# A change to a kernel

A Trainium2 kernel in raw Bass. Each change is traced through the code before it is run; then its result is given, and at the end why.

## The inputs

From the reference program:

~~~python
D_MODEL = 1024
BATCH = 1
SEQ = 1024
DEPTH = 1
CHUNK = 64
HEAD_DIM = 64
SB_HEADS = D_MODEL // 4 // HEAD_DIM
SB_WIDTH = SB_HEADS * HEAD_DIM
SB_BLOCK = 128
LRU_WIDTH = D_MODEL // 2
LRU_BLOCKS = 8
LRU_BLOCK_DIM = LRU_WIDTH // LRU_BLOCKS
LRU_C = 8.0
CONV_WIDTH = 4
SWA_HEADS = D_MODEL // 4 // HEAD_DIM
SWA_KV_HEADS = 2
SWA_GROUP = SWA_HEADS // SWA_KV_HEADS
SWA_WIDTH = SWA_HEADS * HEAD_DIM
SWA_KV_WIDTH = SWA_KV_HEADS * HEAD_DIM
WINDOW = 128
WINDOW_CHUNKS = WINDOW // CHUNK
REL_BUCKETS = 32
REL_MAX_DIST = 128
D_MIX = SB_WIDTH + LRU_WIDTH + SWA_WIDTH
D_IN = 3 * SB_WIDTH + 2 * LRU_WIDTH + SWA_WIDTH + 2 * SWA_KV_WIDTH
D_FF = 4 * D_MODEL
EPS = 1e-6
NEG_INF = -1e30
kernel_name = "hymba_style_sb_rglru_swa_encoder"
_drawn_inputs = setup_inputs
def setup_inputs(seed: int = 0) -> dict:
    key = jax.random.key(seed)
    ks = jax.random.split(key, 20)
    f32 = jnp.float32
    L = DEPTH
    def nrm(k, shape, scale):
        return jax.random.normal(k, shape, f32) * scale
    def gain(k, shape):
        return 1.0 + 0.05 * jax.random.normal(k, shape, f32)
    a0 = jax.random.uniform(ks[10], (L, LRU_WIDTH), f32, 0.9, 0.999)
    return {
        "x": jax.random.normal(ks[0], (BATCH, SEQ, D_MODEL), f32),
        "g_pre_mix": gain(ks[1], (L, D_MODEL)),
        "w_in": nrm(ks[2], (L, D_MODEL, D_IN), D_MODEL ** -0.5),
        "conv_w": nrm(ks[3], (L, CONV_WIDTH, LRU_WIDTH), CONV_WIDTH ** -0.5),
        "conv_b": nrm(ks[4], (L, LRU_WIDTH), 0.01),
        "lru_wa": nrm(ks[5], (L, LRU_BLOCKS, LRU_BLOCK_DIM, LRU_BLOCK_DIM), LRU_BLOCK_DIM ** -0.5),
        "lru_ba": nrm(ks[6], (L, LRU_WIDTH), 0.01),
        "lru_wx": nrm(ks[7], (L, LRU_BLOCKS, LRU_BLOCK_DIM, LRU_BLOCK_DIM), LRU_BLOCK_DIM ** -0.5),
        "lru_bx": nrm(ks[8], (L, LRU_WIDTH), 0.01),
        "lru_lambda": jnp.log(a0) - jnp.log1p(-a0),
        "swa_sinks": nrm(ks[9], (L, SWA_HEADS), 0.5),
        "rel_bias": nrm(ks[11], (REL_BUCKETS, SWA_HEADS), 0.5),
        "g_group": gain(ks[12], (L, D_MIX)),
        "w_out": nrm(ks[13], (L, D_MIX, D_MODEL), D_MIX ** -0.5),
        "g_post_mix": gain(ks[14], (L, D_MODEL)),
        "g_pre_mlp": gain(ks[15], (L, D_MODEL)),
        "w_ff_in": nrm(ks[16], (L, D_MODEL, D_FF), D_MODEL ** -0.5),
        "w_ff_out": nrm(ks[17], (L, D_FF, D_MODEL), D_FF ** -0.5),
        "g_post_mlp": gain(ks[18], (L, D_MODEL)),
    }
def setup_inputs(seed=0):
    import zlib
    import numpy as np
    out = dict(_drawn_inputs(seed))
    spreads = {}
    factors = {'lru_ba': 41.591, 'lru_bx': 29.392, 'swa_sinks': 200.0}
    for name, (base, spread) in spreads.items():
        noise = np.random.default_rng([zlib.crc32(name.encode()), seed]).standard_normal(out[name].shape)
        drawn = base * np.exp(spread * noise) if base else spread * noise
        out[name] = __import__('jax').numpy.asarray(drawn.astype(out[name].dtype))
    for name, factor in factors.items():
        out[name] = (out[name] * factor).astype(out[name].dtype)
    return out
~~~

## The kernel

This version passes the check below. Parts that the changes do not touch are left out, as marked.

~~~python
import math
from contextlib import ExitStack
import numpy as np
import concourse.bass as bass
from concourse import mybir
F32 = mybir.dt.float32
F32R = mybir.dt.float32r
U32 = mybir.dt.uint32
ALU = mybir.AluOpType
ACT = mybir.ActivationFunctionType
AX_X = mybir.AxisListType.X
P = 128
BANK = 512
S = 1024
D = 1024
HEAD = 64
CHUNK = 64
DFF = 4 * D
# ... lines 19 to 27 left out
TOK = S // P
# ... lines 29 to 36 left out
CHUNK_FF = 1024
STAGES = 2 * DFF // CHUNK_FF
PRODUCTS = 7
P1, P2, P6, P5, P7, P3, P4 = range(PRODUCTS)
FRESH = (P1, P2, P5)
A_SLOTS, B_SLOTS = 3, 4
COLUMNS = {"g_pre_mix": KD, "g_pre_mlp": KD, "g_group": KD, "conv_w": CONV_WIDTH * LRU_TILES,
# ... lines 44 to 54 left out
def encoder_layer(nc, x, w_in, lru_wa, lru_wx, swa_sinks, rel_bias, w_out, g_post_mix, w_ff_in,
# ... lines 56 to 58 left out
    with ExitStack() as ctx:
        K = 1024
        base = (nc.sbuf_base + 31) // 32 * 32
        ACT_AT, W_AT, STAGE_AT, Y_AT, X_AT, WORK_AT, CONST_AT = (
# ... lines 63 to 65 left out
        def at(name, shape, offset, dt=F32):
            return nc.alloc_sbuf_tensor_at(name, shape, dt, offset=offset)
# ... lines 68 to 71 left out
        def sem(name):
            return ctx.enter_context(nc.semaphore(name))
# ... lines 74 to 80 left out
        sb_r = (at("sb_r0", [P, S], ACT_AT + 32 * K), at("sb_r1", [P, S], ACT_AT + 36 * K),
                at("sb_r2", [P, S], X_AT + 32 * K))
        sb_mask = at("sb_mask", [P, S], X_AT + 36 * K)
# ... lines 84 to 90 left out
        ut = (at("ut0", [P, KD, BANK], X_AT + 16 * K), at("ut1", [P, KD, BANK], ACT_AT + 48 * K))
        h_back = (at("h_back0", [P, 4, D], X_AT + 16 * K), at("h_back1", [P, 4, D], ACT_AT + 48 * K))
        a_sum = at("a_sum", [P, 4, BANK], W_AT)
        junk_late = at("junk_late", [P, D], W_AT)
        b_op = at("b_op", [P, B_SLOTS, 2, 2, BANK], W_AT + 8 * K, F32R)
        a_op = at("a_op", [P, A_SLOTS, 2, 2, BANK], ACT_AT, F32R)
        wq21 = at("wq21", [P, 4, BANK], X_AT)
        wq12 = at("wq12", [P, 4, BANK], X_AT + 8 * K)
        wq22 = at("wq22", [P, 4, BANK], ACT_AT + 32 * K)
        w_sum = at("w_sum", [P, 4, BANK], ACT_AT + 40 * K)
        wq11 = at("wq11", [P, 4, BANK], X_AT + 32 * K)
        w_hi = at("w_hi", [P, 2, 2048], W_AT, F32R)
        w_lo = at("w_lo", [P, 2, 2048], W_AT + 16 * K, F32R)
        stage = at("stage", [P, 2, 1024], STAGE_AT)
        y = at("y", [P, TOK, D], Y_AT)
        xr = at("xr", [P, 10, S], X_AT)
        f_hi = at("f_hi", [P, OUT_K, S], X_AT, F32R)
# ... lines 108 to 114 stand in the diff
                      at("out_gained3", [P, 2, D], ACT_AT + 32 * K))
        work = at("work", [P, 6, S], WORK_AT)
        ident = const("ident", P)
        ones = const("ones", 1)
        rs_row = const("rs_row", S)
        bias_band = const("bias_band", 2 * P)
        columns_c = const("columns_c", sum(COLUMNS.values()))
        first = [sum(list(COLUMNS.values())[:i]) for i in range(len(COLUMNS))]
        g_pre_mix_c, g_pre_mlp_c, g_group_c, conv_w_c, conv_b_c, ba_c, bx_c, lam_c = (
            columns_c[:, at:at + width] for at, width in zip(first, COLUMNS.values()))
# ... lines 125 to 132 left out
        sumsq_b = const("sumsq_b", TOK)
# ... lines 134 to 148 left out
        ps = ctx.enter_context(nc.psum_tensor("ps", [P, 8, BANK], F32))
        wt_slots = (work[:, 4, :], work[:, 5, :], rs_row)
# ... lines 151 to 168 left out
        sumsq_ready, rs0_ready, rstd_ready = (
            sem("sumsq_ready"), sem("rs0_ready"), sem("rstd_ready"))
# ... lines 171 to 201 left out
        wq_loaded = [sem(f"wq_loaded{i}") for i in range(4)]
        a_hi_ready, a_lo_ready, b_hi_ready, b_lo_ready = (
            sem("a_hi_ready"), sem("a_lo_ready"), sem("b_hi_ready"), sem("b_lo_ready"))
        half_done, product_done = sem("half_done"), sem("product_done")
# ... lines 206 to 213 stand in the diff
        block = ctx.enter_context(nc.Block())
        def proj_bank(g, n, half):
            return 2 * n + half + (4 if g == 1 else 0)
        CQ, C_KV = 6, 7
# ... lines 218 to 229 left out
               work[:, 2, :], work[:, 3, :]]
        def w_slot(t, slot, kind):
            v = t[:, slot, :]
            return (v.rearrange("p (k n) -> p k n", k=KD) if kind == "in"
# ... lines 234 to 241 stand in the diff
            return 1 + max(GAINED.index((i, c)) for c in range(2))
        def gained_rows(i):
            return y_gained[(0, 1, 0, 2)[i // 2]][:, i % 2, :]
        def h_rows(i):
# ... lines 246 to 274 left out
        def slot_free(eng, g):
            if 2 <= g < N_IN + 2:
                eng.wait_ge(proj_ready, 4 * (g - 1))
            elif g >= N_IN + 2:
# ... lines 279 to 302 left out
            return WINDOW_ROWS + FILL_UNITS.index(u)
        def bank_out(n):
            return 7 if n < N_EARLY else 4 + (n - N_EARLY + 3) % 4
# ... lines 306 to 311 stand in the diff
            n, kk = divmod(half, 2)
            if kk:
                eng.wait_ge(product_done, 2 * n + 2)
            else:
                eng.wait_ge(half_done, n + 1)
        def act_reads(n):
            count = 0
            for s, i in (divmod(m, PRODUCTS) for m in range(n)):
                if i in (P1, P6, P5, P4) and (s % 2 == 0 or s == 1):
                    count += 2
            return count
        def dve_reads(n):
            count = 0
# ... lines 325 to 330 stand in the diff
            return 4 * (s // 2) + F_ORDER.index(name) + 1
        IN_SUMS = ("T2", "S2", "T3", "S3", "S4", "T4", "T1")
        SUMS = (IN_SUMS, ("T2", "S1", *IN_SUMS[1:]))
        LAST_SUMS = ("T2", "S1", "S2", "T3", "S3", "T4", "S4")
        def sum_count(s, name):
# ... lines 336 to 339 left out
            if s == 0 and name == "T2":
                return 2
            ahead = 2 + sum(len(SUMS[r % 2]) for r in range(s))
            return ahead + (SUMS[s % 2] if s < STAGES - 1 else LAST_SUMS).index(name) + 1
        @block.sync
        def _(sp):
            def half_granule(dst, src, piece, slot):
                if not (isinstance(piece, int) and piece < 2):
                    sp.wait_ge(w_lo_ready, piece - 1)
                sp.dma_start(dst, src).then_inc(stage_loaded[slot], 16)
# ... lines 350 to 422 left out
            sp.dma_start(rs_row[:, :], g_post_mix.partition_broadcast(P)).then_inc(rows_loaded, 16)
# ... lines 424 to 428 left out
            def block_of(s, i, j):
                at_chunk = CHUNK_FF * (s // 2)
                if s % 2:
                    rows, cols = at_chunk + BANK * i, BANK * j
                    w = w_ff_out[0]
                else:
                    rows, cols = BANK * i, at_chunk + BANK * j
                    w = w_ff_in[0]
                return w[rows:rows + BANK, cols:cols + BANK].rearrange("(k p) n -> p k n", p=P)
# ... lines 438 to 450 left out
            sp.dma_start(rs_row[:, :], g_post_mlp.partition_broadcast(P)).then_inc(rows_loaded, 16)
            for s in range(1, STAGES):
                sp.wait_ge(b_lo_ready, halves(s - 1, P7))
# ... lines 454 to 456 left out
                sp.wait_ge(b_lo_ready, halves(s - 1, P3))
                sp.dma_start(wq22[:, :, :], block_of(s, 1, 1)).then_inc(wq_loaded[3], 16)
                sp.wait_ge(b_lo_ready, halves(s - 1, P4))
                sp.dma_start(wq21[:, :, :], block_of(s, 1, 0)).then_inc(wq_loaded[2], 16)
            for i in range(TOK):
                sp.wait_ge(h_stored[i], 16)
            sp.wait_ge(a_lo_ready, halves(STAGES - 2, P4))
# ... lines 464 to 470 stand in the diff
                    sp.wait_ge(out_ready, FINAL.index(i) + 1)
                sp.dma_start(out[0, P * i:P * (i + 1), :], y[:, i, :]).then_inc(out_stored, 16)
            sp.wait_ge(out_stored, 16 * TOK)
        @block.gpsimd
        def _(pool):
# ... lines 476 to 480 left out
            after(nc.gpsimd.memset(ident[:, :], 0.0))
            nc.gpsimd.affine_select(out=ident[:, :], in_=ident[:, :], compare_op=ALU.not_equal,
# ... lines 483 to 492 left out
            for c in range(LRU_TILES):
# ... lines 494 to 499 left out
                after(nc.gpsimd.tensor_scalar(poly, poly, 0.044715, 1.0, ALU.mult, ALU.add))
                nc.gpsimd.tensor_tensor(poly, poly, g, ALU.mult).then_inc(gelu_poly, 1)
            def sum_squares(grp, tiles):
                pool.wait_ge(grp_sq, sum(len(x) for x in GROUPS[:grp + 1]))
                while len(tiles) > 1:
                    for a, b in zip(tiles[0::2], tiles[1::2]):
                        ins = nc.gpsimd.tensor_tensor(a, a, b, ALU.add)
# ... lines 507 to 530 left out
            for i in range(TOK - 1):
# ... lines 532 to 534 left out
                nc.gpsimd.tensor_tensor(gained_rows(i), y[:, i, :], rs_row[:, :],
                                        ALU.mult).then_inc(y_gain_done, 1)
        @block.tensor
        def _(pe):
            def three_passes(dst, stat, mov, first, last, chained=False):
                nc.tensor.matmul(dst, stat[0], mov[0], start=first, stop=False,
                                 skip_group_check=chained)
                nc.tensor.matmul(dst, stat[0], mov[1], start=False, stop=False,
                                 skip_group_check=chained)
                return nc.tensor.matmul(dst, stat[1], mov[0], start=False, stop=last,
                                        skip_group_check=chained)
            def first_granule(half):
                whi, wlo = w_slot(w_hi, 0, "in"), w_slot(w_lo, 0, "in")
                toks = slice(BANK * half, BANK * (half + 1))
                for k in range(KD):
# ... lines 550 to 552 left out
                    for n in range(2):
                        cols = slice(P * n, P * (n + 1))
                        mm = three_passes(ps[:, proj_bank(0, n, half), :],
                                          (whi[:, k, cols], wlo[:, k, cols]),
# ... lines 557 to 560 left out
            def feature_major(g, n, half):
                whi, wlo = w_slot(w_hi, g % 2, "in"), w_slot(w_lo, g % 2, "in")
                for k in range(KD):
                    cols = slice(P * n, P * (n + 1))
# ... lines 565 to 604 left out
            def group_sums(grp, bank, squares):
                pe.wait_ge(sq_summed, grp + 1)
                for i in range(TOK):
                    mm = nc.tensor.matmul(ps[:, bank, i:i + 1], squares[:, P * i:P * (i + 1)],
                                          ones[:, :], start=i == 0, stop=True,
                                          skip_group_check=True)
# ... lines 611 to 712 left out
            def scores(u):
# ... lines 714 to 721 left out
                for c in range(pieces(2 * u)):
                    cols = slice(BANK * c, min(BANK * (c + 1), keys(2 * u)))
# ... lines 724 to 805 left out
            def turn_hidden_inputs(ts):
                for t in ts:
# ... lines 808 to 811 left out
                    elif t < 8:
# ... lines 813 to 815 left out
                    for i in range(4):
                        mm = nc.tensor.transpose(ps[:, turned_bank(t), P * i:P * (i + 1)],
                                                 h_rows(4 * half + i)[:, P * k:P * (k + 1)],
                                                 ident[:, :])
                    mm.then_inc(xt_ready, 1)
            for e, (s, g) in enumerate(OUT_ORDER):
# ... lines 822 to 826 left out
                for i, k in enumerate((2, 0)):
# ... lines 828 to 830 left out
                    token_major((N_IN + g) % 2, act_hi, act_lo, s, (k, k + 1), bank_out(n + i),
                                first=k, last=k + 1).then_inc(y_ready, 1)
# ... lines 833 to 837 left out
            def half_product(s, n, kk, k, t, fresh):
                half = 2 * n + kk
                a, b = a_op[:, (half + 2) % A_SLOTS], b_op[:, (half + 3) % B_SLOTS]
                cols = slice(P * t, P * (t + 1))
                stat, mov = (a, b) if s % 2 else (b, a)
                return three_passes(ps[:, 4 * (n % 2) + t, :],
                                    (stat[:, 0, k, cols], stat[:, 1, k, cols]),
# ... lines 845 to 848 left out
            def product(s, i):
                n = PRODUCTS * s + i
                last = n == N_PRODUCTS - 1
                for kk in range(2):
                    pe.wait_ge(a_lo_ready, 2 * n + kk + 1)
                    pe.wait_ge(b_lo_ready, 2 * n + kk + 1)
                    if kk == 0 and n >= 2:
                        if act_reads(n - 1):
                            pe.wait_ge(act_evicted, act_reads(n - 1))
                        if dve_reads(n - 1):
                            pe.wait_ge(dve_evicted, dve_reads(n - 1))
                    elif n == 0 and kk == 0:
                        turns_off(pe, 3)
                    if last:
                        continue
                    for k in range(2):
                        for t in range(4):
                            if n == 0:
                                turn_hidden_inputs(TURNS_AT[kk].get(4 * k + t, ()))
                            elif n == 1 and kk == 0 and k == 0:
                                turn_off(pe, 2 * KD - 4 + t)
                            mm = half_product(s, n, kk, k, t, i in FRESH)
                            if kk == 1 and k == 1 and t % 2:
                                mm.then_inc(product_done, 1)
                    if kk == 0:
                        mm.then_inc(half_done, 1)
                if last:
                    for t in range(4):
# ... lines 877 to 879 left out
                        mm.then_inc(product_done, 1)
            for s in range(STAGES):
                for i in range(PRODUCTS):
# ... lines 883 to 901 stand in the diff
            n_step = [0]
            def after(ins):
                n_step[0] += 1
                ins.then_inc(act_step, 1)
                act.wait_ge(act_step, n_step[0])
            def round_weights(s, slot):
                nc.scalar.copy(w_hi[:, slot, 1024 * s:1024 * (s + 1)], stage[:, s, :])\
# ... lines 909 to 918 left out
            def squares(i, junk, rows=None):
                if n_squares[0]:
                    act.wait_ge(sumsq_ready, n_squares[0])
                n_squares[0] += 1
                nc.scalar.activation(junk, y[:, i, :] if rows is None else rows, ACT.Square,
                                     accum_out=sumsq[:, i:i + 1]).then_inc(sumsq_ready, 1)
            def first_rsqrt(cols, used):
                act.wait_ge(sumsq_ready, n_squares[0])
# ... lines 927 to 929 left out
                after(nc.scalar.activation(ln_var[:, cols], sumsq[:, cols], ACT.Ln,
                                           scale=1.0 / D, bias=eps_c[:, :]))
                nc.scalar.activation(rs0[:, cols], ln_var[:, cols], ACT.Exp, scale=-0.5)\
                    .then_inc(rs0_ready, 1)
            def spread_copy():
                act.wait_ge(rs_spread, 1)
                for half in range(2):
                    ins = nc.scalar.copy(rs_row[:, BANK * half:BANK * (half + 1)],
                                         ps[:, 5 + 2 * half, :])
                ins.then_inc(rs_row_ready, 1)
            def group_rsqrt(grp):
                cols = slice(TOK * grp, TOK * (grp + 1))
                act.wait_ge(grp_var, grp + 1)
                after(nc.scalar.activation(ln_var[:, cols], var[:, cols], ACT.Ln))
                nc.scalar.activation(rs0[:, cols], ln_var[:, cols], ACT.Exp, scale=-0.5)\
# ... lines 945 to 952 left out
            def round_quarter(q):
                s, odd = divmod(q, 2)
                act.wait_ge(stage_loaded[s] if odd else quarter_loaded[s], 16)
                nc.scalar.copy(w_hi[:, 0, BANK * q:BANK * (q + 1)],
# ... lines 957 to 969 left out
            nc.scalar.copy(rel_row, ps[0:4, 4, 0:REL_SPAN + 1]).then_inc(rel_copied, 1)
# ... lines 971 to 1035 left out
            def window_value_copies():
                act.wait_ge(cv_turned, 1)
                for b in range(2):
                    nc.scalar.copy(cvtok[:, 4 * b:4 * b + 4, :], ps[:, 4 + b, :]).then_inc(cv_copied, 1)
# ... lines 1040 to 1149 left out
            for n in range(2):
                nc.scalar.activation(work[:, 4 + n, :], o_t[n], ACT.Square).then_inc(grp_sq, 1)
# ... lines 1152 to 1174 left out
            def a_source(s, i, kk):
# ... lines 1176 to 1185 left out
                if i in (P1, P2, P4):
                    first = 4 * (i != P1) + 2 * kk
# ... lines 1188 to 1207 left out
            def round_a(n, kk):
                half = 2 * n + kk
                src = a_source(*divmod(n, PRODUCTS), kk)
                if half >= A_SLOTS:
                    half_read(act, half - A_SLOTS)
                nc.scalar.copy(a_op[:, (half + 2) % A_SLOTS, 0], src).then_inc(a_hi_ready, 1)
            def round_b(n, kk):
                half = 2 * n + kk
                src = b_source(*divmod(n, PRODUCTS), kk)
                if half >= B_SLOTS:
                    half_read(act, half - B_SLOTS)
                nc.scalar.copy(b_op[:, (half + 3) % B_SLOTS, 0], src).then_inc(b_hi_ready, 1)
# ... lines 1220 to 1223 left out
            def evict(n):
                s, i = divmod(n, PRODUCTS)
                if i not in (P1, P6, P5, P4) or s % 2 and s > 1:
                    return
                if s == 1 and i == P1:
                    for t in range(6, TOK):
                        act.wait_ge(h_stored[t], 16)
                if s % 2 == 0 and i == P1 and s:
                    act.wait_ge(a_lo_ready, halves(s - 1, P4))
                    act.wait_ge(sums_ready, sum_count(s - 1, "T1"))
                if s % 2 == 0 and i == P4:
                    act.wait_ge(a_lo_ready, halves(s, P7))
                for pair in range(2):
                    act.wait_ge(product_done, 2 * n + pair + 1)
                    ts = slice(2 * pair, 2 * pair + 2)
                    if s % 2:
                        first = 2 * pair + (0 if i in (P1, P6) else 4)
                        c = 0 if i in (P1, P4) else 1
                        dst = y[:, first:first + 2, BANK * c:BANK * (c + 1)]
                    else:
                        dst = {P1: f11, P6: f12, P5: f22, P4: f21}[i][:, ts, :]
                    b = 4 * (n % 2) + 2 * pair
                    if s % 2 == 0 and i == P4:
                        nc.scalar.activation(dst, ps[:, b:b + 2, :], ACT.Relu)\
                            .then_inc(act_evicted, 1)
                    else:
                        nc.scalar.copy(dst, ps[:, b:b + 2, :]).then_inc(act_evicted, 1)
                if s % 2 == 0 and i == P4:
                    act.wait_ge(act_evicted, act_reads(n + 1))
                    nc.scalar.activation(f21[:, :, :], f21[:, :, :], ACT.Square)\
                        .then_inc(f_ready, 1)
            n_relu = [0]
            def relu_squared(s, i):
                f = {P2: f11, P7: f22, P3: f12}[i]
                act.wait_ge(dve_evicted, dve_reads(PRODUCTS * s + i + 1))
# ... lines 1259 to 1261 left out
                nc.scalar.activation(f[:, :, :], f[:, :, :], ACT.Square).then_inc(f_ready, 1)
# ... lines 1263 to 1290 left out
            round_operands(1, [0])
            turned((12, 13, 14, 15))
            round_operands(1, [1])
            SQUARES_AT = {1: (6,), 2: (7,), 3: (0,), 4: (1,), 5: (2,), 6: (3,), 7: (4,), 8: (5,)}
# ... lines 1295 to 1303 stand in the diff
                if n:
                    evict(n - 1)
                    if n + 1 < N_PRODUCTS:
                        round_operands(n + 1)
                    for t in SQUARES_AT.get(n, ()):
                        scaled_squares(t)
                if s % 2 == 0 and i in (P6, P3, P4):
                    relu_squared(s, i - 1 if i != P6 else P2)
                if n == last + P7:
                    act.wait_ge(a_lo_ready, halves(STAGES - 1, P7))
                    act.wait_ge(dve_evicted, dve_reads(last + P2 + 1))
                    for i in range(4):
                        late_squares(i, 0, sumsq_b)
                if n == last + P3:
                    act.wait_ge(dve_evicted, dve_reads(last + P7 + 1))
                    for i in range(4, TOK):
# ... lines 1320 to 1327 stand in the diff
                after(nc.scalar.activation(ln_var[:, i:i + 1], sumsq[:, i:i + 1], ACT.Ln,
# ... lines 1329 to 1334 stand in the diff
                        nc.scalar.activation(rstd_diag[:, j, :], ident[:, :], ACT.Copy,
                                             scale=rstd[:, j:j + 1]).then_inc(diag_ready, 1)
            for i, bank in BY_TENSOR.items():
                act.wait_ge(sums_in_banks, i + 1)
                nc.scalar.copy(y[:, i, :], ps[:, bank:bank + 2, :].rearrange("p b n -> p (b n)"))\
                    .then_inc(out_by_act, 1)
        @block.vector
        def _(dve):
# ... lines 1343 to 1347 left out
            def rest_weights(g, s, slot):
                dve.wait_ge(w_hi_ready, 2 * g + s + 1)
                cols = slice(1024 * s, 1024 * (s + 1))
                nc.vector.tensor_tensor(w_lo[:, slot, cols], stage[:, s, :],
                                        w_hi[:, slot, cols].bitcast(F32), ALU.subtract)\
# ... lines 1353 to 1356 left out
            def newton(cols):
                v, r0, t, r = var[:, cols], rs0[:, cols], rs_t[:, cols], rstd[:, cols]
# ... lines 1359 to 1361 left out
                return nc.vector.scalar_tensor_tensor(out=r, in0=t, scalar=1.5, in1=r0,
                                                      op0=ALU.add, op1=ALU.mult)
            def rsqrt(cols, ready):
                dve.wait_ge(rs0_ready, ready)
                after(nc.vector.tensor_scalar(var[:, cols], sumsq[:, cols], 1.0 / D, EPS,
                                              ALU.mult, ALU.add))
                newton(cols).then_inc(rstd_ready, 1)
                dve.wait_ge(rstd_ready, ready)
            def group_variance(grp, bank):
                cols = slice(TOK * grp, TOK * (grp + 1))
                dve.wait_ge(grp_sum, grp + 1)
                nc.vector.tensor_scalar(var[:, cols], ps[:, bank, 0:TOK],
                                        1.0 / (P * len(GROUPS[grp])), EPS, ALU.mult, ALU.add)\
# ... lines 1375 to 1388 left out
            def rest_quarter(q):
                s, odd = divmod(q, 2)
                dve.wait_ge(w_hi_ready if odd else quarter_hi, s + 1)
                cols = slice(BANK * q, BANK * (q + 1))
                nc.vector.tensor_tensor(w_lo[:, 0, cols], stage[:, s, BANK * odd:BANK * (odd + 1)],
                                        w_hi[:, 0, cols].bitcast(F32), ALU.subtract)\
# ... lines 1395 to 1409 left out
            after(nc.vector.tensor_tensor(decay_c[:, :], decay_c[:, :], lam_t[:, :], ALU.add))
# ... lines 1411 to 1452 left out
            def copy_scaled(g, half, n):
                dve.wait_ge(proj_ready, 4 * g + 2 * half + n + 1)
                toks = slice(BANK * half, BANK * (half + 1))
                src = ps[:, proj_bank(g, n, half), :]
# ... lines 1457 to 1493 left out
            def window_max(h):
# ... lines 1495 to 1506 left out
                first = int(h < 2)
# ... lines 1508 to 1549 left out
            def backward(t, first, n):
                last = t[:, first + n - 1:first + n]
# ... lines 1552 to 1598 left out
            def mix_tiles(j):
# ... lines 1600 to 1603 left out
                for i in tiles:
# ... lines 1605 to 1608 left out
                    nc.vector.scalar_tensor_tensor(
                        out=y[:, i, :], in0=gained_rows(i), scalar=rstd[:, i:i + 1],
                        in1=x_again[:, i, :] if i < 4 else work[:, i - 4, :],
                        op0=ALU.mult, op1=ALU.add).then_inc(h_ready, 1)
# ... lines 1613 to 1617 left out
            def mix_rows(e):
                s, g = OUT_ORDER[e]
                cols = slice(BANK * (g % 2), BANK * (g % 2 + 1))
                for grp in (1, 2):
# ... lines 1622 to 1630 left out
                    nc.vector.scalar_tensor_tensor(
# ... lines 1632 to 1634 left out
                        op0=ALU.mult, op1=ALU.add).then_inc(y_added, 1)
# ... lines 1636 to 1642 left out
            def a_source(s, i, kk):
                ks = slice(2 * kk, 2 * kk + 2)
                if s % 2:
                    return {P1: f11, P2: f12, P6: f11, P5: f21, P7: a_sum, P3: f12,
                            P4: f22}[i][:, ks, :]
                if i in (P1, P2, P4):
                    first = 4 * (i != P1) + 2 * kk
                    return ut[int(i == P4)][:, first:first + 2, :]
                return {P6: a_sum, P5: ut[1], P7: f21, P3: a_sum}[i][:, ks, :]
# ... lines 1652 to 1658 left out
            def rest_b(n, kk):
                half = 2 * n + kk
                slot = b_op[:, (half + 3) % B_SLOTS]
                src = {P1: wq11, P2: wq21, P6: wq11, P5: w_sum, P7: wq12, P3: wq22,
                       P4: wq21}[n % PRODUCTS][:, 2 * kk:2 * kk + 2, :]
                dve.wait_ge(b_hi_ready, half + 1)
                nc.vector.tensor_tensor(slot[:, 1], src, slot[:, 0].bitcast(F32),
                                        ALU.subtract).then_inc(b_lo_ready, 1)
            def rest_operands(n, kks=range(2)):
                if n == N_PRODUCTS:
# ... lines 1669 to 1672 left out
            def block_sum(s, name):
                u11, u12, u21, u22 = ut[0][:, 0:4], ut[0][:, 4:8], ut[1][:, 0:4], ut[1][:, 4:8]
                if name[0] == "T":
                    out, a, b = {"T1": (w_sum, wq12, wq11), "T2": (wq11, wq22, w_sum),
                                 "T3": (wq12, wq22, wq12), "T4": (wq21, wq21, wq11)}[name]
                    for block in {"T1": (0, 1), "T2": (3,), "T3": (), "T4": ()}[name]:
                        dve.wait_ge(wq_loaded[block], 16 * (s + 1))
                    if name != "T1":
                        dve.wait_ge(sums_ready, sum_count(s, "T2" if name == "T4" else "T1"))
                elif s % 2:
                    out, a, b = {"S1": (f21, f21, f22), "S2": (f11, f21, f11),
                                 "S3": (a_sum, f22, f11), "S4": (f12, f12, f11)}[name]
                    if name == "S1":
                        dve.wait_ge(f_ready, f_count(s, "f21"))
                    else:
                        dve.wait_ge(sums_ready, sum_count(s, "S1" if name == "S2" else "S2"))
                else:
                    out, a, b = {"S1": (u21, u21, u22), "S2": (a_sum, u21, u11),
                                 "S3": (f21, u22, a_sum), "S4": (a_sum, u12, a_sum)}[name]
                    if name == "S1":
                        turns_off(dve, 2 * KD - 1)
                    else:
                        dve.wait_ge(sums_ready, 3 if name == "S2" else sum_count(s, "S2"))
                nc.vector.tensor_tensor(out[:, :, :], a[:, :, :], b[:, :, :],
                                        ALU.add if name == "S1" else ALU.subtract)\
                    .then_inc(sums_ready, 1)
            n_evicted = [0]
            def added(dst, bank):
                n_evicted[0] += 1
                nc.vector.tensor_tensor(dst, dst, ps[:, bank:bank + 2, :], ALU.add)\
                    .then_inc(dve_evicted, 1)
            def evict_hidden(n, s, i):
                if i not in (P2, P7, P3):
                    return
                f = {P2: f11, P7: f22, P3: f12}[i]
                copied = {P2: P1, P7: P5, P3: P6}[i]
                dve.wait_ge(act_evicted, act_reads(PRODUCTS * s + copied + 1))
                for pair in range(2):
                    dve.wait_ge(product_done, 2 * n + pair + 1)
                    added(f[:, 2 * pair:2 * pair + 2, :], 4 * (n % 2) + 2 * pair)
            def evict_output(n, s, i):
                half, c = {P1: (0, 0), P2: (0, 0), P6: (0, 1), P5: (1, 1), P7: (1, 1),
                           P3: (0, 1), P4: (1, 0)}[i]
                if s == 1:
                    if i in (P1, P6, P5, P4):
                        return
                    copied = {P2: P1, P7: P5, P3: P6}[i]
                    dve.wait_ge(act_evicted, act_reads(PRODUCTS * s + copied + 1))
                elif s == 3 and i == P4:
                    dve.wait_ge(act_evicted, act_reads(PRODUCTS * (s - 1)))
                dve.wait_ge(dve_evicted, n_evicted[0])
                for pair in range(2):
                    dve.wait_ge(product_done, 2 * n + pair + 1)
# ... lines 1726 to 1731 stand in the diff
                    evict_output(n, s, i)
                else:
                    evict_hidden(n, s, i)
            n_gained = [0]
            def gained_half(i, c):
# ... lines 1737 to 1743 stand in the diff
            mix_rows(0)
            for j in range(3):
                for e in range(4 * j + 1, 4 * j + 5):
                    mix_rows(e)
# ... lines 1748 to 1757 left out
            block_sum(0, "T1")
            turned((9, 11))
            rest_operands(1, [0])
            block_sum(0, "T2")
            rest_operands(1, [1])
# ... lines 1763 to 1768 stand in the diff
                    evict(n - 1)
                    rest_operands(n + 1, range(2) if i == P2 else [1])
                for name in (SUMS_AT if s < STAGES - 1 else LAST_SUMS_AT)[i]:
# ... lines 1772 to 1778 stand in the diff
                    dve.wait_ge(sumsq_ready, 3 * TOK)
                    after(nc.vector.scalar_tensor_tensor(out=e, in0=norm_x, scalar=EPS, in1=norm_x,
                                                         op0=ALU.mult, op1=ALU.mult))
                    after(nc.vector.scalar_tensor_tensor(out=e, in0=sumsq[:, :], scalar=1.0 / D,
                                                         in1=e, op0=ALU.mult, op1=ALU.add))
# ... lines 1784 to 1786 left out
                if s == STAGES - 1 and i in (P5, P7):
# ... lines 1788 to 1790 left out
                    dve.wait_ge(dve_evicted, dve_reads(PRODUCTS * s + P2 + 1))
                    for tile in ((0, 1) if i == P5 else (2, 3)):
                        gained_half(tile, 0)
            def final_tile(i):
                nc.vector.scalar_tensor_tensor(out=y[:, i, :], in0=out_gained[i // 2][:, i % 2, :],
                                               scalar=rstd[:, i:i + 1],
                                               in1=h_back[i // 4][:, i % 4, :],
                                               op0=ALU.mult, op1=ALU.add).then_inc(out_ready, 1)
            def final_rsqrt(tiles, count):
                cols = slice(tiles[0], tiles[-1] + 1)
                dve.wait_ge(sumsq_ready, 4 * TOK + tiles[-1] + 1)
                after(nc.vector.scalar_tensor_tensor(out=var[:, cols], in0=sumsq[:, cols],
                                                     scalar=1.0 / D, in1=var_b[:, cols],
                                                     op0=ALU.mult, op1=ALU.add))
# ... lines 1805 to 1822 stand in the diff
            dve.wait_ge(b_lo_ready, halves(STAGES - 1, P4))
            dve.wait_ge(sumsq_ready, 4 * TOK)
            dve.wait_ge(eps_row_ready, 1)
            nc.vector.scalar_tensor_tensor(out=var_b[:, :], in0=sumsq_b[:, :], scalar=1.0 / D,
# ... lines 1827 to 1854 stand in the diff
def laid_out(inputs):
    def in_tiles(name):
        v = np.asarray(inputs[name])[0].reshape(-1, P)
        if name == "g_group":
            last = v[-2:].reshape(2, 2, HEAD).transpose(1, 0, 2).reshape(2, P)
            v = np.concatenate([v[:-2], last])
# ... lines 1861 to 1880 left out
~~~

## The check

Each version is built for the chip and then run in the instruction-level simulator with its race detector on. The run must end, and the outputs must be finite and agree with the reference within bounds. A version can fail by a data race, a semaphore race, a deadlock, NaN or inf, wrong values, a read of memory that it has not written, or a refusal by the build. The simulator fills memory that was never written with NaN and refuses most reads of bytes that still belong to an earlier tile.

## Change 1, to the kernel above

~~~diff
--- before.py
+++ after.py
@@ -108,7 +108,7 @@
         f_lo = at("f_lo", [P, OUT_K, S], X_AT + 16 * K, F32R)
         y_gained = (at("y_gained0", [P, 2, D], STAGE_AT), at("y_gained1", [P, 2, D], X_AT + 8 * K),
                     at("y_gained2", [P, 2, D], ACT_AT + 24 * K))
-        rstd_diag = at("rstd_diag", [P, 2, P], X_AT)
+        rstd_diag = at("rstd_diag", [P, 3, P], X_AT)
         out_gained = (at("out_gained0", [P, 2, D], X_AT + 32 * K),
                       at("out_gained1", [P, 2, D], ACT_AT + 40 * K),
                       at("out_gained2", [P, 2, D], X_AT + 8 * K),
@@ -206,8 +206,8 @@
         act_evicted, dve_evicted = sem("act_evicted"), sem("dve_evicted")
         f_relu, f_ready, sums_ready = sem("f_relu"), sem("f_ready"), sem("sums_ready")
         var_b_ready, eps_row_ready = sem("var_b_ready"), sem("eps_row_ready")
-        diag_ready, sums_in_banks, out_by_act = (
-            sem("diag_ready"), sem("sums_in_banks"), sem("out_by_act"))
+        diag_ready, sums_in_banks, out_by_act, h_seeded = (
+            sem("diag_ready"), sem("sums_in_banks"), sem("out_by_act"), sem("h_seeded"))
         h_loaded, out_gain_done, out_ready, out_stored = (
             sem("h_loaded"), sem("out_gain_done"), sem("out_ready"), sem("out_stored"))
         act_step, dve_step, pool_step = sem("act_step"), sem("dve_step"), sem("pool_step")
@@ -234,8 +234,8 @@
                     else v.rearrange("p (k n) -> p k n", k=OUT_K))
         MIX_SETS = ((0, 1), (2, 3), (4, 5), (6, 7))
         N_ROOTS = 1 + len(MIX_SETS)
-        BY_TENSOR = {0: 0, 1: 2}
-        FINAL = (2, 3, 4, 5, 6, 7)
+        BY_TENSOR = {0: 0, 1: 2, 2: 4}
+        FINAL = (3, 4, 5, 6, 7)
         GAINED = ((0, 0), (1, 0), (2, 0), (3, 0), (4, 1), (5, 1), (6, 1), (7, 1),
                   (0, 1), (1, 1), (2, 1), (3, 1), (4, 0), (5, 0), (6, 0), (7, 0))
         def gains_of(i):
@@ -306,6 +306,7 @@
         def added_to(n):
             return n - N_EARLY
         N_PRODUCTS = PRODUCTS * STAGES
+        LAST_BANKS = 4 * ((N_PRODUCTS - 1) % 2)
         def halves(s, i):
             return 2 * (PRODUCTS * s + i) + 2
         def half_read(eng, half):
@@ -325,6 +326,10 @@
             for s, i in (divmod(m, PRODUCTS) for m in range(n)):
                 if i in (P2, P3, P7) or s % 2 and s > 1:
                     count += 2
+                if s == STAGES - 1 and i == P7:
+                    count += 2
+                if s == STAGES - 1 and i == P4:
+                    count -= 2
             return count
         F_ORDER = ("f11", "f22", "f12", "f21")
         def f_count(s, name):
@@ -464,7 +469,7 @@
             for half in range(2):
                 sp.dma_start(h_back[half][:, :, :], h_dram[BANK * half:BANK * (half + 1), :]
                              .rearrange("(i p) d -> p i d", p=P)).then_inc(h_loaded, 16)
-            for i in (2, 3, 0, 4, 5, 1, 6, 7):
+            for i in (3, 0, 4, 1, 5, 6, 2, 7):
                 if i in BY_TENSOR:
                     sp.wait_ge(out_by_act, i + 1)
                 else:
@@ -883,19 +888,14 @@
                     if s == 0 and i == P2:
                         turn_hidden_inputs((14, 15))
                     product(s, i)
-            pe.wait_ge(h_loaded, 32)
-            pe.wait_ge(dve_evicted, dve_reads(N_PRODUCTS - 1))
             for i, bank in BY_TENSOR.items():
-                for c in range(2):
-                    nc.tensor.matmul(ps[:, bank + c, :], ident[:, :],
-                                     h_back[0][:, i, BANK * c:BANK * (c + 1)],
-                                     start=True, stop=False)
+                pe.wait_ge(h_seeded, i + 1)
                 pe.wait_ge(diag_ready, i + 1)
                 pe.wait_ge(out_gain_done, gains_of(i))
                 for c in range(2):
                     mm = nc.tensor.matmul(ps[:, bank + c, :], rstd_diag[:, i, :],
-                                          out_gained[0][:, i, BANK * c:BANK * (c + 1)],
-                                          start=False, stop=True)
+                                          out_gained[i // 2][:, i % 2, BANK * c:BANK * (c + 1)],
+                                          start=False, stop=True, skip_group_check=True)
                 mm.then_inc(sums_in_banks, 1)
         @block.scalar
         def _(act):
@@ -1295,9 +1295,13 @@
             def late_squares(i, c, total):
                 n_squares[0] += 1
                 act.wait_ge(sumsq_ready, n_squares[0] - 1)
-                nc.scalar.activation(junk_late[:, BANK * c:BANK * (c + 1)],
-                                     y[:, i, BANK * c:BANK * (c + 1)], ACT.Square,
+                src = (y[:, i, BANK * c:BANK * (c + 1)] if total is sumsq_b or i < 4
+                       else ps[:, LAST_BANKS + i - 4, :])
+                nc.scalar.activation(junk_late[:, BANK * c:BANK * (c + 1)], src, ACT.Square,
                                      accum_out=total[:, i:i + 1]).then_inc(sumsq_ready, 1)
+            def seed(i, bank):
+                nc.scalar.copy(ps[:, bank:bank + 2, :].rearrange("p b n -> p (b n)"),
+                               h_back[0][:, i, :]).then_inc(h_seeded, 1)
             last = PRODUCTS * (STAGES - 1)
             for n in range(N_PRODUCTS):
                 s, i = divmod(n, PRODUCTS)
@@ -1320,8 +1324,10 @@
                         late_squares(i, 1, sumsq_b)
             act.wait_ge(sumsq_ready, n_squares[0])
             for i in range(TOK):
-                act.wait_ge(dve_evicted, dve_reads(last + P3) + i // 2 + 1 if i < 4
-                            else dve_reads(last + P3 + 1) + i - 3)
+                if i < 4:
+                    act.wait_ge(dve_evicted, dve_reads(last + P3) + i // 2 + 1)
+                else:
+                    act.wait_ge(product_done, 2 * (N_PRODUCTS - 1) + i - 3)
                 late_squares(i, 1 - i // 4, sumsq)
                 act.wait_ge(var_b_ready, 1)
                 act.wait_ge(sumsq_ready, n_squares[0])
@@ -1329,6 +1335,14 @@
                                            scale=1.0 / D, bias=var_b[:, i:i + 1]))
                 nc.scalar.activation(rs0[:, i:i + 1], ln_var[:, i:i + 1], ACT.Exp, scale=-0.5)\
                     .then_inc(rs0_ready, 1)
+                if i == 3:
+                    act.wait_ge(h_loaded, 32)
+                    act.wait_ge(dve_evicted, dve_reads(N_PRODUCTS - 1))
+                    seed(0, BY_TENSOR[0])
+                    seed(1, BY_TENSOR[1])
+                if i == 6:
+                    act.wait_ge(out_gain_done, gains_of(5))
+                    seed(2, BY_TENSOR[2])
                 if i == 5:
                     act.wait_ge(rstd_ready, N_ROOTS + 1)
                     for j in BY_TENSOR:
@@ -1726,6 +1740,11 @@
                     first = 4 * half + 2 * pair
                     added(y[:, first:first + 2, BANK * c:BANK * (c + 1)],
                           4 * (n % 2) + 2 * pair)
+                    if s == STAGES - 1 and i == P7:
+                        n_evicted[0] += 1
+                        banks = ps[:, LAST_BANKS + 2 * pair:LAST_BANKS + 2 * pair + 2, :]
+                        nc.vector.tensor_tensor(banks, banks, y[:, first:first + 2, 0:BANK],
+                                                ALU.add).then_inc(dve_evicted, 1)
             def evict(n):
                 s, i = divmod(n, PRODUCTS)
                 if s % 2:
@@ -1737,7 +1756,12 @@
                 assert GAINED[n_gained[0]] == (i, c)
                 n_gained[0] += 1
                 cols = slice(BANK * c, BANK * (c + 1))
-                nc.vector.tensor_tensor(out_gained[i // 2][:, i % 2, cols], y[:, i, cols], rs_row[:, cols],
+                src = y[:, i, cols]
+                if i >= 4 and c == 0:
+                    dve.wait_ge(product_done, 2 * (N_PRODUCTS - 1) + i - 3)
+                    dve.wait_ge(sumsq_ready, 4 * TOK + i + 1)
+                    src = ps[:, LAST_BANKS + i - 4, :]
+                nc.vector.tensor_tensor(out_gained[i // 2][:, i % 2, cols], src, rs_row[:, cols],
                                         ALU.mult).then_inc(out_gain_done, 1)
             SUMS_AT = (("T2", "S1", "S2"), ("T3",), ("S3",), ("S4",), ("T4",), (), ("T1",))
             LAST_SUMS_AT = (("T2", "S1", "S2"), ("T3",), ("S3", "T4"), ("S4",), (), (), ())
@@ -1763,6 +1787,9 @@
             block_sum(0, "S1")
             for n in range(N_PRODUCTS):
                 s, i = divmod(n, PRODUCTS)
+                if s % 2 and i == P1:
+                    block_sum(s, "T2")
+                    block_sum(s, "S1")
                 if n:
                     if i != P2:
                         rest_operands(n + 1, [0])
@@ -1772,7 +1799,7 @@
                     if name == "T1":
                         if s + 1 < STAGES:
                             block_sum(s + 1, name)
-                    elif s % 2 or name != "S1" and (s or name != "T2"):
+                    elif name != "S1" and (s and s % 2 == 0 or name != "T2"):
                         block_sum(s, name)
                 if n == 2 * PRODUCTS - 1:
                     e = var[:, 0:TOK]
@@ -1805,18 +1832,6 @@
                 dve.wait_ge(rs0_ready, N_ROOTS + 1 + tiles[-1])
                 newton(cols).then_inc(rstd_ready, 1)
                 dve.wait_ge(rstd_ready, N_ROOTS + count)
-            last_sum = {}
-            def last_tile_sum(t):
-                n = N_PRODUCTS - 1
-                dve.wait_ge(product_done, 2 * n + t + 1)
-                n_evicted[0] += 1
-                nc.vector.tensor_tensor(y[:, 4 + t, 0:BANK], y[:, 4 + t, 0:BANK],
-                                        ps[:, 4 * (n % 2) + t, :], ALU.add)\
-                    .then_inc(dve_evicted, 1)
-                last_sum[4 + t] = n_evicted[0]
-            def summed_gained(i):
-                dve.wait_ge(dve_evicted, last_sum[i])
-                gained_half(i, 0)
             def final(i):
                 dve.wait_ge(out_gain_done, gains_of(i))
                 final_tile(i)
@@ -1827,28 +1842,20 @@
                                            in1=eps_row, op0=ALU.mult, op1=ALU.add)\
                 .then_inc(var_b_ready, 1)
             dve.wait_ge(dve_evicted, n_evicted[0])
-            gained_half(4, 1)
-            gained_half(5, 1)
-            last_tile_sum(0)
-            gained_half(6, 1)
-            gained_half(7, 1)
-            last_tile_sum(1)
+            for i in range(4, TOK):
+                gained_half(i, 1)
             for i in range(4):
                 gained_half(i, 1)
             dve.wait_ge(h_loaded, 32)
             dve.wait_ge(var_b_ready, 1)
             final_rsqrt(range(4), 1)
-            last_tile_sum(2)
-            final(2)
-            last_tile_sum(3)
+            gained_half(4, 0)
+            gained_half(5, 0)
             final(3)
-            summed_gained(4)
-            summed_gained(5)
+            gained_half(6, 0)
+            gained_half(7, 0)
             final_rsqrt((4, 5, 6, 7), 2)
-            final(4)
-            final(5)
-            for i in (6, 7):
-                summed_gained(i)
+            for i in range(4, TOK):
                 final(i)
 INPUTS = ["x", "w_in", "lru_wa", "lru_wx", "swa_sinks", "rel_bias", "w_out", "g_post_mix", "w_ff_in",
           "w_ff_out", "g_post_mlp"]
~~~

### Trace

1. The hunks, in order.
- `rstd_diag` grows from [P,2,P] to [P,3,P] at X_AT.
- New semaphore `h_seeded`.
- `BY_TENSOR` gains tile 2 on banks 4,5, and `FINAL` loses tile 2.
- New `LAST_BANKS`.
- `dve_reads` adds 2 for the last stage's P7 and takes 2 off for its P4.
- SP's store order changes.
- PE drops its identity matmuls and two waits. It waits on `h_seeded` and adds onto the seeded banks with `start=False`.
- ACT squares tiles 4..7 from PSUM, and gains `seed`.
- DVE's `evict_output` adds y into the banks at the last P7.
- `gained_half` reads PSUM for (i>=4, c=0).
- T2 and S1 of odd stages move earlier, and the SUMS filter changes.
- `last_tile_sum` and `summed_gained` go, and the tail is reordered.

2. Constants. STAGES = 2*4096/1024 = 8, so N_PRODUCTS = 56 and the last product is n=55. `LAST_BANKS` = 4*(55%2) = 4. The last stage starts at 49: P7 is n=53 (banks 4..7), P3 is n=54 (banks 0..3), P4 is n=55 (banks 4..7).

3. Does P4 add onto P7's banks, or overwrite the y put there? The start-flag lines of `half_product` are left out, but `FRESH = (P1, P2, P5)` excludes P4. The algebra agrees: P4 evicts alone to (1,0), with a = f22 and b = wq21 - wq11 (T4). Block (1,0) is right only if its bank already holds P1+P6+P7, so the chain P1, P6, P7, P4 accumulates in banks 4..7. The Trainium skill (PSUM page) says a VectorE write leaves the has_written bits alone and a matmul without first_mm adds where they are set. P7's matmuls set them on every column, so P4 adds onto U3 + y.

4. Is P7's own result spoiled by the in-place add? For pair 0, `added(y[:, 4:6, 512:1024], 4)` reads banks 4,5. The next DVE instruction in program order reads the same two banks itself and writes `banks` = banks + y[:, 4:6, 0:512]. Pair 1 does the same with 6,7. The y half was last written at stage 5's P4, and `dve.wait_ge(dve_evicted, n_evicted[0])` covers that write. One input is PSUM and the other SBUF, and the output is fp32, which is legal. While pair 0 runs, PE may still write banks 6,7, never 4,5, because `product_done` 2n+1 follows t=1 of the final k.

5. Does PE wait for this write before P4? At n=55, kk=0, it waits for `dve_reads(54)`. That includes m=53, now 4 increments (y, bank, y, bank), matching the two `n_evicted` bumps per pair. The wait stands before `if last: continue`. It is ordered.

6. Other users of the count. `dve_reads(55)` = all evictions through P3, equal to `n_evicted[0]` after evict(54). `dve_reads(last + P3) + i // 2 + 1` counts P3's pair 0 for tiles 0,1 and pair 1 for 2,3. `dve_reads(last + P7 + 1)` includes all four. The -2 for P4 matches the absence of any eviction at n=55.

7. T2 and S1 moved ahead. At n=7s, T2 overwrites wq11, which P1's operand rounding reads. Both `rest_operands` halves for P1 were issued during iteration n-1, and each `rest_b` waited for `b_hi_ready`, so ACT had read too. S1 waits for f21's square, made in ACT's evict(n-1), with product n-1 complete. Could that cycle? PE's product n-1 needs operands already produced, and dve_reads(n-2), already met. ACT's evict(n-1) needs nothing of P2's lows, and ACT rounds P2's operands only after that evict, so DVE gave up no early progress. No deadlock.

8. Filter. For odd s, T2 and S1 are now excluded from the loop and run once beforehand. For even s>0, T2 stays. For s=0, neither runs. The issue order T2, S1, S2, ... is unchanged, so `sum_count` holds.

9. Gained order. The tail issues (4..7,1), (0..3,1), (4,0), (5,0), (6,0), (7,0), exactly `GAINED` after the first four. So gains_of(0)=9, gains_of(2)=11, gains_of(3)=12, gains_of(5)=14.

10. Bank collisions at the tail. ACT's square of tile 4 reads bank 4 after product_done 111; PE is then writing bank 5 or above. The last product increments per t (its body is partly omitted). DVE's `gained_half(4, 0)` waits for product_done 111 and sumsq_ready 37, after ACT's read. Tiles 5, 6, 7 use 38, 39, 40 the same way. No same-bank pair overlaps.

11. Seeds. At i=3 ACT waits for `h_loaded` 32 and `dve_reads(55)`, so P3's matmuls and DVE's reads of banks 0..3 are over. It writes banks 0,1, then 2,3. PE's waits for `h_seeded` 1 and `diag_ready` 1 let it write 0,1 only after both of these seeds, since ACT makes the diagonals at i=5. At i=6 ACT waits for out_gain_done 14, so DVE has read banks 4 and 5; ACT's own squares of them precede. DVE continues on 6,7. PE takes 4,5 after `h_seeded` 3.

12. Do the seeds survive? P3's matmuls set the bits on all columns of banks 0..3 and P4's on 4,5. `start=False` therefore adds onto h. The rule that only a zero seed is safe concerns unknown bits; here the preceding matmuls fix them. `skip_group_check=True` covers the reopened group. Scalar copy to PSUM is fp32 and may write there.

13. Deadlock around the tail. ACT i=0..3 needs P3's evictions and `var_b_ready`, which DVE gives before any late wait. DVE's `final_rsqrt(range(4), 1)` needs sumsq 36 and rs0_ready N_ROOTS+4, both issued before the seeds. ACT at i=5 needs rstd N_ROOTS+1, issued before `gained_half(4, 0)`. DVE's (5,0) needs sumsq 38, incremented before that ACT wait. ACT's wait for 14 follows its square of tile 6. DVE's (7,0) needs 40, reached after seed(2), whose wait needs only (5,0). PE has issued all of P4 before its `h_seeded` waits. No cycle.

14. Diagonals. The third slice takes X_AT+1024..1535 bytes, inside the old wq21. ACT writes it at i=5 after product_done 112, hence after P4's low parts were taken from wq21. `rstd` 0..3 are written by one newton before N_ROOTS+1. PE's `out_gained[i // 2][:, i % 2]` gives out_gained[1], slot 0, for tile 2, the same slot `gained_half` fills, and it waits for 11.

15. Stores. DVE finals run 3,4,5,6,7, matching `FINAL`. ACT writes tiles 0,1,2, each after `sums_in_banks` i+1. SP's list names all eight once and its waits are all reachable. Old sums in y[4..7, 0:512] have no remaining reader except the P7 add; the squares and gains use PSUM, and the final tile overwrites them.

16. Weighing. No fault was found. The riskiest access is DVE's write into banks 4..7 between P7 and P4. It is closed by `pe.wait_ge(dve_evicted, dve_reads(n - 1))` with the raised count, and by the non-fresh chain. The left-out start and group flags leave a small residue. The forecast is that the version passes.

Verdict before the run: it passes the check (chance of passing: 87 in 100).

### Result

The version passed the check. It also gave the right result on a Trainium2 chip.

## Why change 1 passed

A near version failed with a data race:

~~~text
PsumBankConflict: PSUM bank conflict (core 0): DVE READ(ps) and the earlier Activation READ(ps) both use PSUM bank 4, partitions 0-31, and nothing orders them: the earlier instruction is Activation instruction #655 and engine DVE is only synchronized with Activation instructions through #652.
Prior Instruction I-7282 : ACT Activation wait:S[sumsq_ready]>=36 out=[dt.float32@junk_late_72_set:[[1024, 128], [1, 512]], dt.float32@sumsq_105_set+4:[[8, 128], [1, 1]]] in=[dt.float32@ps_set+2048:[[4096, 128], [1, 512]], 0, 1, 0] func=ActivationFunctionType.Square  update:S[sumsq_ready]++1
[cut]
~~~

From that version to this one:

~~~diff
--- before.py
+++ after.py
@@ -1760,4 +1760,5 @@
                 if i >= 4 and c == 0:
                     dve.wait_ge(product_done, 2 * (N_PRODUCTS - 1) + i - 3)
+                    dve.wait_ge(sumsq_ready, 4 * TOK + i + 1)
                     src = ps[:, LAST_BANKS + i - 4, :]
                 nc.vector.tensor_tensor(out_gained[i // 2][:, i % 2, cols], src, rs_row[:, cols],
~~~

The risky spot is the tail, where tiles 4 to 7 of the last product stay in PSUM banks 4 to 7 and both ACT and DVE read them. ACT's `late_squares` and DVE's `gained_half` each wait for `product_done` 2 * 55 + i - 3, which orders them after PE but not against each other. The added `dve.wait_ge(sumsq_ready, 4 * TOK + i + 1)` supplies that order: for tile 4 it asks for 37, and ACT's square of tile 4 waits at 36 and raises the count to 37 on completion.

The near version lacked only that line. Its message names the pair's ACT side exactly: a Square with `wait:S[sumsq_ready]>=36` reading `ps_set+2048`, which is 4 * 512, bank 4. The DVE read is likely the multiply of `gained_half(4, 0)`. DVE's previous wait on `sumsq_ready` was 36, in `final_rsqrt(range(4), 1)`, one short.

The deciding rule stands in the message and in the Trainium skill's PSUM page: two engines may not use one bank and quadrant unordered, reads against reads included. The same wait gives 38, 39 and 40 for tiles 5, 6 and 7.

The in-place add at P7 is safe through PE's wait on `dve_reads(54)` and because P4 is not in `FRESH`.

The trace in hindsight. The forecast was right. Step 10 decided it: it paired ACT's square with `gained_half(4, 0)` on bank 4 and closed the pair with 37, then 38, 39 and 40 for the others, the line the near version lacked. The recount agrees: P7 is product 53 with four DVE increments, P4 is 55 on banks 4 to 7, `gains_of(5)` is 14. Step 3 rested on the left-out start flags of `half_product`, and step 10 on the partly omitted body of the last product. The right values in the simulator and on the chip settle that P4 adds onto the y put in banks 4 to 7, and that the seeded banks keep h.

To carry over. When a change makes a second engine read a result directly from PSUM, check that the two readers of each bank are ordered against each other by a completion count, since both waiting for the matmul does not do that.
